# A change to a kernel

A Trainium2 kernel in raw Bass. Each change is traced through the code before it is run; then its result is given, and at the end why.

## The inputs

From the reference program:

~~~python
D_MODEL = 2048
BATCH = 1
SEQ = 256
DEPTH = 1
N_META = 16
D_MIX = D_MODEL
GLA_HEADS = 4
GLA_DK = 128
GLA_DV = 256
GLA_DK_TOT = GLA_HEADS * GLA_DK
GLA_DV_TOT = GLA_HEADS * GLA_DV
GLA_RANK = 16
GLA_TAU = 16.0
GLA_CHUNK = 64
FOX_HEADS = 8
FOX_HD = 128
FOX_W = FOX_HEADS * FOX_HD
FOX_BLOCK = 128
PAD_FRONT = FOX_BLOCK - N_META
N_GROUPS = 4
EXPERTS_PER_GROUP = 8
TOP_K = 2
D_EXPERT = 512
EPS = 1e-6
SPLIT_SIZES = (FOX_W, FOX_W, FOX_W, FOX_HEADS, GLA_DK_TOT, GLA_DK_TOT, GLA_DV_TOT, GLA_DV_TOT, GLA_RANK)
D_IN_PROJ = 3 * FOX_W + FOX_HEADS + 2 * GLA_DK_TOT + 2 * GLA_DV_TOT + GLA_RANK
kernel_name = "hymba_gla_fox_hiermoe_block"
_drawn_inputs = setup_inputs
def setup_inputs(seed: int = 0) -> dict:
    key = jax.random.key(seed)
    ks = jax.random.split(key, 20)
    nrm = jax.random.normal
    D = D_MODEL
    return {
        "x": nrm(ks[0], (BATCH, SEQ, D), jnp.float32),
        "meta_tokens": nrm(ks[1], (N_META, D), jnp.float32),
        "norm1_g": 1.0 + 0.02 * nrm(ks[2], (DEPTH, D), jnp.float32),
        "w_in": nrm(ks[3], (DEPTH, D, D_IN_PROJ), jnp.float32) * D ** -0.5,
        "b_fox_f": 3.0 + 0.1 * nrm(ks[4], (DEPTH, FOX_HEADS), jnp.float32),
        "gla_w_gate2": nrm(ks[5], (DEPTH, GLA_RANK, GLA_DK_TOT), jnp.float32) * GLA_RANK ** -0.5,
        "gla_b_gate": 0.1 * nrm(ks[6], (DEPTH, GLA_DK_TOT), jnp.float32),
        "gla_norm_g": 1.0 + 0.02 * nrm(ks[7], (DEPTH, GLA_DV), jnp.float32),
        "fox_norm_g": 1.0 + 0.02 * nrm(ks[8], (DEPTH, FOX_HD), jnp.float32),
        "w_out": nrm(ks[9], (DEPTH, D_MIX, D), jnp.float32) * D_MIX ** -0.5,
        "norm2_g": 1.0 + 0.02 * nrm(ks[10], (DEPTH, D), jnp.float32),
        "w_router_group": nrm(ks[11], (DEPTH, D, N_GROUPS), jnp.float32) * D ** -0.5,
        "b_router_group": 0.01 * nrm(ks[12], (DEPTH, N_GROUPS), jnp.float32),
        "w_router_expert": nrm(ks[13], (DEPTH, N_GROUPS, D, EXPERTS_PER_GROUP), jnp.float32) * D ** -0.5,
        "b_router_expert": 0.01 * nrm(ks[14], (DEPTH, N_GROUPS, EXPERTS_PER_GROUP), jnp.float32),
        "w_exp_gate": nrm(ks[15], (DEPTH, N_GROUPS, EXPERTS_PER_GROUP, D, D_EXPERT), jnp.float32) * D ** -0.5,
        "w_exp_up": nrm(ks[16], (DEPTH, N_GROUPS, EXPERTS_PER_GROUP, D, D_EXPERT), jnp.float32) * D ** -0.5,
        "w_exp_down": nrm(ks[17], (DEPTH, N_GROUPS, EXPERTS_PER_GROUP, D_EXPERT, D), jnp.float32) * D_EXPERT ** -0.5,
        "norm_f_g": 1.0 + 0.02 * nrm(ks[18], (D,), jnp.float32),
    }
def setup_inputs(seed=0):
    import zlib
    import numpy as np
    out = dict(_drawn_inputs(seed))
    spreads = {}
    factors = {'gla_norm_g': 3.63,
     'b_router_group': 19.363,
     'b_router_expert': 8.0,
     'norm_f_g': 8.093,
     'fox_norm_g': 4.615,
     'norm2_g': 3.414}
    for name, (base, spread) in spreads.items():
        noise = np.random.default_rng([zlib.crc32(name.encode()), seed]).standard_normal(out[name].shape)
        drawn = base * np.exp(spread * noise) if base else spread * noise
        out[name] = __import__('jax').numpy.asarray(drawn.astype(out[name].dtype))
    for name, factor in factors.items():
        out[name] = (out[name] * factor).astype(out[name].dtype)
    return out
~~~

## The kernel

This version passes the check below. Parts that the changes do not touch are left out, as marked.

~~~python
from contextlib import ExitStack
import concourse.bass as bass
from concourse import mybir
F32 = mybir.dt.float32
F32R = mybir.dt.float32r
U32 = mybir.dt.uint32
ALU = mybir.AluOpType
ACT = mybir.ActivationFunctionType
AX = mybir.AxisListType.X
P = 128
EPS = 1e-6
GLA_TAU = 16.0
# ... lines 13 to 20 left out
def hybrid_layer(nc, x, meta_tokens, norm1_g, w_in, b_fox_f, gla_w_gate2, gla_b_gate, gla_norm_g,
                 fox_norm_g, w_out, norm2_g, w_router_group, b_router_group, w_router_expert,
                 b_router_expert, w_exp_gate, w_exp_up, w_exp_down, norm_f_g, out):
    _, SEQ, D = x.shape
    META = meta_tokens.shape[0]
    L = META + SEQ
    KD = D // P
    TT = SEQ // P
# ... lines 29 to 33 left out
    G, E8 = w_router_expert.shape[1], w_router_expert.shape[3]
    E = G * E8
    FE = w_exp_gate.shape[4]
    RANK = gla_w_gate2.shape[1]
    NCH = SEQ // CHUNK
# ... lines 39 to 43 left out
    NB = GLA_BLOCKS + FOX_COLS // P
# ... lines 45 to 48 left out
    U_IN = 1
    U_OUT = U_IN + NB
    NOUT = (D // 512) * (D // 512)
    U_EXP = U_OUT + NOUT
# ... lines 53 to 55 left out
    assert KD * P == UNIT and FE == 512 and D == 2048 and 2 * RAW % SPLIT == 0
    win = w_in[0].rearrange("(p k) n -> p k n", k=KD)
# ... lines 58 to 61 left out
    with ExitStack() as ctx:
        def sem(name):
            return ctx.enter_context(nc.semaphore(name))
        class Area:
            def __init__(self, at):
                self.at = at
            def __call__(self, name, shape, dt=F32):
                size = 4
                for n in shape[1:]:
                    size *= n
                t = nc.alloc_sbuf_tensor_at(name, shape, dt, offset=self.at)
                self.at += (size + 31) // 32 * 32
                assert self.at <= SBUF_END, name
                return t
        SBUF_END = nc.sbuf_top
        keep = Area((nc.sbuf_base + 31) // 32 * 32)
        raw = [keep(f"raw{i}", [P, UNIT]) for i in range(RAW)]
        hi = [keep(f"hi{i}", [P, HALF], F32R) for i in range(SPLIT)]
        lo = [keep(f"lo{i}", [P, HALF], F32R) for i in range(SPLIT)]
        early = Area(keep.at)
        resid = keep("resid", [P, TT, D])
        keep_resid_end = keep.at
        ident = keep("ident", [P, P])
        above = keep("above", [P, P])
        chunkm = keep("chunkm", [P, P])
        ones = keep("ones", [P, P])
        rstd = keep("rstd", [P, L])
        count = keep("count", [P, CHUNK + 1])
        rowno = keep("rowno", [P, 1])
        g1 = keep("g1", [P, KD])
# ... lines 92 to 97 stand in the diff
        fbias = keep("fbias", [FH, 1])
        stat = keep("stat", [P, 8])
        stat2 = keep("stat2", [P, 8])
        ct = early("ct", [FH, 4, L])
        cq = early("cq", [P, TT, FH])
# ... lines 103 to 107 left out
        assert early.at <= keep_resid_end
        proj_area = Area(keep.at)
        proj = proj_area("proj", [P, NB, L])
        temp = Area(proj_area.at)
# ... lines 112 to 118 left out
        mtmp_area = Area(proj_area.at)
        mtmp = [mtmp_area(f"mtmp{i}", [P, SEQ]) for i in range(2)]
        xn_area = Area(keep.at)
# ... lines 122 to 124 left out
        u_area = Area(temp.at)
        uh = u_area("uh", [P, KD, L], F32R)
        ul = u_area("ul", [P, KD, L], F32R)
        head = Area(temp.at)
        sel = head("sel", [FH, FH, P])
        qs = [head(f"qs{i}", [P, SEQ]) for i in range(2)]
# ... lines 131 to 135 left out
        mix_area = Area(temp.at)
        mixh = mix_area("mixh", [P, KD, SEQ], F32R)
        mixl = mix_area("mixl", [P, KD, SEQ], F32R)
        ex = Area(keep.at)
        g2b = ex("g2b", [P, D])
        u2 = ex("u2", [P, TT, D])
# ... lines 142 to 153 left out
        for name, n in (("lg", G + E), ("gp", 8), ("gm", 8), ("gi", 8), ("ge", 8), ("oh", G), ("sel8", 8),
# ... lines 155 to 160 left out
        u2_area = Area(ex.at)
        u2h = u2_area("u2h", [P, TT, D], F32R)
        u2l = u2_area("u2l", [P, TT, D], F32R)
        ex2 = Area(u2_area.at)
        yrow = ex2("yrow", [SLOTS, D])
        ylo = ex2("ylo", [SLOTS, D])
        xs = ex2("xs", [P, KD, 2 * SLOTS], F32R)
        hs = ex2("hs", [P, FE // P, 2 * SLOTS], F32R)
        xg = ex2("xg", [P, 512])
        glo = ex2("glo", [SLOTS, FE])
# ... lines 171 to 177 stand in the diff
        scratch = nc.dram_tensor("expert_rows", [2 * SEQ, D], F32)
        bank = [ctx.enter_context(nc.psum_tensor(f"bank{i}", [P, 512], F32)) for i in range(8)]
        masks_ready = sem("masks_ready")
        a2_zero = sem("a2_zero")
        heads_consts = sem("heads_consts")
# ... lines 183 to 188 stand in the diff
        rstd_ready = sem("rstd_ready")
        raw_zero = sem("raw_zero")
        narrow_in = sem("narrow_in")
        raw_in = [sem(f"raw_in{i}") for i in range(RAW)]
        hi_ready = sem("hi_ready")
# ... lines 194 to 242 left out
        resid_ready = sem("resid_ready")
        u2_ready = sem("u2_ready")
        u2h_ready = sem("u2h_ready")
        u2l_ready = sem("u2l_ready")
        u2_t = sem("u2_t")
        u2t_a = sem("u2t_a")
        logits = sem("logits")
# ... lines 250 to 289 left out
        def hi_unit(act, c, m=0):
# ... lines 291 to 293 left out
            for s in range(2):
# ... lines 295 to 297 left out
                act.copy(hi[g % SPLIT][:, :], raw[slot(c)][:, s * HALF:(s + 1) * HALF]).then_inc(hi_ready, 1)
        def lo_unit(dve, c, m=0):
            for s in range(2):
# ... lines 301 to 304 left out
                dve.tensor_tensor(lo[g % SPLIT][:, :], raw[slot(c)][:, s * HALF:(s + 1) * HALF],
                                  hi[g % SPLIT][:, :].bitcast(F32), ALU.subtract).then_inc(lo_ready, 1)
# ... lines 307 to 328 left out
        def _(sp):
            sp.dma_start(resid[:, :, :], x[0].rearrange("(t p) d -> p t d", p=P)).then_inc(x_in, 16)
            sp.dma_start(mn[:, :], meta_tokens).then_inc(x_in, 16)
            sp.dma_start(g1[:, :], norm1_g[0].rearrange("(p k) -> p k", k=KD)).then_inc(x_in, 16)
# ... lines 333 to 348 left out
            for n in range(D // 512):
                for q in range(D // 512):
                    load_unit(sp, wout[q * 512:(q + 1) * 512, n * 512:(n + 1) * 512]
                              .rearrange("(k p) n -> p k n", p=P), U_OUT + n * (D // 512) + q)
# ... lines 353 to 368 left out
            n_rounds = sp.value_load(nrounds[0:1, 0:1], min_val=1, max_val=SEQ // SLOTS)
# ... lines 370 to 378 left out
            for t in range(TT):
                for s in range(2):
                    cols = slice(s * D // 2, (s + 1) * D // 2)
                    sp.wait_ge(out_ready, 2 * t + s + 1)
                    sp.dma_start(out_rows[:, t, cols], u2[:, t, cols]).then_inc(stored, 16)
            sp.wait_ge(stored, 16 * TT * 2)
        @block.gpsimd
        def _(pool):
            pool.memset(ones[:, :], 1.0).then_inc(masks_ready, 1)
            pool.wait_ge(masks_ready, 1)
            pool.affine_select(out=ident[:, :], in_=ones[:, 0:P], pattern=[[1, P]], compare_op=ALU.is_equal,
# ... lines 390 to 400 left out
            for dst, src in ((gbias[:, :], gla_b_gate[0].rearrange("(h p) -> p h", p=P)),
# ... lines 402 to 405 left out
                pool.dma_start(dst, src, allow_slow_non_contiguous=True).then_inc(params_in, 16)
            pool.dma_start(wr[:, :, 0:G], w_router_group[0].rearrange("(k p) n -> p k n", p=P)).then_inc(routers_in, 16)
            for g in range(G):
                pool.dma_start(wr[:, :, G + g * E8:G + (g + 1) * E8],
                               w_router_expert[0, g].rearrange("(k p) n -> p k n", p=P)).then_inc(routers_in, 16)
# ... lines 411 to 416 stand in the diff
            pool.memset(a2[1][:, :, :], 0.0).then_inc(a2_zero, 1)
            pool.wait_ge(halves_used, halves(U_OUT))
            pool.memset(sel[:, :, :], 1.0).then_inc(heads_consts, 1)
            pool.wait_ge(heads_consts, 1)
# ... lines 421 to 426 left out
            pool.dma_start(resid[:, :, :], x[0].rearrange("(t p) d -> p t d", p=P)).then_inc(x_again, 16)
            pool.wait_ge(rms_ready, 1)
            for h in range(FH):
                for t in range(TT):
                    i = TT * (GH + h) + t
                    o = proj[:, FQ + h, t * P:(t + 1) * P]
                    pool.tensor_scalar(o, o, rms[:, i:i + 1], None, ALU.mult).then_inc(on_p, 1)
            pool.wait_ge(mixl_ready, KD)
            pool.dma_start(g2b[:, :], norm2_g[0:1, :].broadcast_to([P, D])).then_inc(routers_in, 16)
# ... lines 436 to 441 left out
            pool.wait_ge(u2_ready, TT * (D // 512))
            pool.dma_start(gfb[:, :], norm_f_g.rearrange("(a d) -> a d", a=1).broadcast_to([P, D])).then_inc(routers_in, 16)
            pool.wait_ge(routed, 1)
            n_rounds = pool.value_load(nrounds[0:1, 0:1], min_val=1, max_val=SEQ // SLOTS)
            def named(n):
                pool.wait_ge(idn_ready, n + 1)
                pool.tensor_tensor(idx[:, :], idn[:, :], nil[:, :], ALU.add).then_inc(idx_ready, 1)
            def scatter(n):
# ... lines 450 to 452 left out
                pool.indirect_dma_start(scratch[:, :], bass.IndirectOffsetOnAxis(ap=idx[:, 0:1], axis=0),
                                        yrow[:, :], None, bounds_check=2 * SEQ - 1,
# ... lines 455 to 463 left out
        def _(act):
            steps = [0]
            def own(ins):
                steps[0] += 1
                ins.then_inc(act_step, 1)
                act.wait_ge(act_step, steps[0])
# ... lines 470 to 473 left out
            for k in range(KD):
# ... lines 475 to 480 left out
            own(act.activation(xjunk[:, :], resid[:, 0, :], ACT.Square, accum_out=stat[:, 0:1]))
            hi_unit(act, 2)
            own(act.activation(xjunk[:, :], resid[:, 1, :], ACT.Square, accum_out=stat[:, 1:2]))
            act.activation(xjunk[0:META, :], mn[:, :], ACT.Square, accum_out=stat[0:META, TT:TT + 1]).then_inc(sums_ready, 1)
            root(1, stat2[:, 0:TT + 1], stat[:, 0:TT + 1])
# ... lines 486 to 515 left out
            def gla_v(h):
# ... lines 517 to 519 left out
                own(act.copy(vn[0:META, 0, :], bank[3][0:META, 0:DV]))
                own(act.copy(vn[:, 1, :], bank[3][:, DV:2 * DV]))
                act.copy(vn[:, 2, :], bank[5][:, 0:DV]).then_inc(v_ready, 1)
            def gla_out(h):
                act.wait_ge(o_g, h + 1)
                o = proj[:, GV + VH * h:GV + VH * (h + 1), :].rearrange("p a l -> p (a l)")
                own(act.copy(o[:, 0:TT * DV], bank[6][:, :]))
# ... lines 527 to 550 left out
            def fox_v(h):
# ... lines 552 to 554 left out
                own(act.copy(vf[h % 2][0:META, 0, :], bank[6][0:META, 0:HD]))
                act.copy(vf[h % 2][:, 1:3, :].rearrange("p a b -> p (a b)"), bank[6][:, HD:3 * HD]).then_inc(vf_ready, 1)
            def fox_pt(h):
# ... lines 558 to 560 left out
                act.copy(pt[:, :, :].rearrange("p a b -> p (a b)"), bank[4][:, 0:3 * P]).then_inc(pt_a, 1)
# ... lines 562 to 580 left out
            for k in range(KD):
                if k < GH * VH:
                    act.wait_ge(mix_f, k + 1)
                    act.copy(mixh[:, k, :], mtmp[k % 2][:, :]).then_inc(mixh_ready, 1)
                else:
                    act.wait_ge(mix_t, k + 1)
                    act.activation(mixh[:, k, :], bank[k % 4][:, 0:SEQ], ACT.Copy,
                                   scale=fgain[:, 0:1]).then_inc(mixh_ready, 1)
            def squares(n):
                act.wait_ge(resid_ready, n + 1)
                for t in range(TT):
# ... lines 592 to 620 stand in the diff
            def gathered(q, before):
                act.wait_ge(xs_t, before + q + 1)
                act.copy(xs[:, 4 * q:4 * q + 4, :].rearrange("p k s -> p (k s)"),
                         bank[7][:, :]).then_inc(xs_ready, 1)
            def result_lo(n):
                for q in range(4):
                    act.copy(ylo[:, 512 * q:512 * (q + 1)], bank[2 + q][SLOTS:P, :]).then_inc(ylo_ready, 1)
            def gate_lo(n):
                act.copy(glo[:, :], bank[0][SLOTS:P, :]).then_inc(glo_ready, 1)
# ... lines 630 to 632 left out
            def up_lo(n):
                act.copy(ulo[:, :], bank[1][SLOTS:P, :]).then_inc(ulo_ready, 1)
            def hidden_hi(n):
                act.wait_ge(h_t, n + 1)
                act.copy(hs[:, :, 0:SLOTS], bank[1][:, 0:FE // P * SLOTS]
                         .rearrange("p (k s) -> p k s", s=SLOTS)).then_inc(hsh_ready, 1)
            act.wait_ge(routed, 1)
            n_rounds = act.value_load(nrounds[0:1, 0:1], min_val=1, max_val=SEQ // SLOTS)
# ... lines 641 to 706 left out
            for t in range(TT):
                for s in range(2):
                    cols = slice(s * D // 2, (s + 1) * D // 2)
                    act.wait_ge(summed, 2 * t + s + 1)
                    act.activation(u2[:, t, cols], resid[:, t, cols], ACT.Square,
                                   accum_out=sq2[:, t, s:s + 1]).then_inc(sums_ready, 1)
                root(4 + t, stat2[:, t:t + 1], stat[:, 2 + t:3 + t])
        @block.vector
        def _(dve):
            steps = [0]
            def own(ins):
                steps[0] += 1
                ins.then_inc(dve_step, 1)
                dve.wait_ge(dve_step, steps[0])
            def mean_eps(dst, src, n):
                dve.tensor_scalar(dst, src, 1.0 / n, EPS, ALU.mult, ALU.add).then_inc(root_in, 1)
# ... lines 723 to 725 left out
            for k in range(KD):
                dve.wait_ge(uh_ready, k + 1)
                dve.scalar_tensor_tensor(out=ul[:, k, :], in0=bank[k % 4][:, 0:L], scalar=g1[:, k:k + 1],
                                         in1=uh[:, k, :].bitcast(F32), op0=ALU.mult,
                                         op1=ALU.subtract).then_inc(ul_ready, 1)
# ... lines 731 to 733 left out
            mean_eps(stat2[:, 0:TT + 1], stat[:, 0:TT + 1], D)
            dve.wait_ge(root_out, 1)
            own(dve.reciprocal(stat2[:, 0:TT + 1], stat[:, 0:TT + 1]))
            dve.wait_ge(masks_ready, 7)
            for t in range(TT + 1):
                dve.tensor_scalar(diag[:, t, :], ident[:, :], stat2[:, t:t + 1], None, ALU.mult).then_inc(diag_ready, 1)
# ... lines 740 to 743 left out
            def proj_scaled(c, m=0):
# ... lines 745 to 747 left out
                dve.tensor_tensor(out, bank_of(c)[:, 0:L], rstd[:, :], ALU.mult).then_inc(proj_out, 1)
# ... lines 749 to 756 left out
            def gates_in():
                dve.wait_ge(params_in, 16 * 5)
                dve.wait_ge(halves_used, halves(1))
                dve.tensor_tensor(zt[:, :], bank[7][Z_AT:Z_AT + RANK, 0:L], rstd[Z_AT:Z_AT + RANK, :],
                                  ALU.mult).then_inc(z_ready, 1)
                own(dve.tensor_tensor(ct[:, 0, :], bank[7][0:FH, 0:L], rstd[0:FH, :], ALU.mult))
                own(dve.tensor_scalar(ct[:, 0, :], ct[:, 0, :], fbias[:, 0:1], None, ALU.add))
                own(dve.scalar_tensor_tensor(out=ct[:, 1, :], in0=ct[:, 0, :], scalar=-1.0, in1=ct[:, 0, :],
                                             op0=ALU.mult, op1=ALU.max))
                dve.tensor_scalar(ct[:, 0, :], ct[:, 0, :], 0.0, None, ALU.min).then_inc(fgate_d, 1)
            def fox_cumulated():
                dve.wait_ge(fgate_d, 1)
                dve.wait_ge(fgate_a, 1)
                own(dve.tensor_tensor(ct[:, 0, :], ct[:, 0, :], ct[:, 1, :], ALU.subtract))
                own(dve.tensor_tensor_scan(ct[:, 2, :], ones[0:FH, 0:1].broadcast_to([FH, L]), ct[:, 0, :], 0.0, ALU.mult, ALU.add))
                dve.tensor_scalar(ct[:, 3, :], ct[:, 2, :], -1.0, None, ALU.mult).then_inc(fgate_d, 1)
            def gla_in():
                dve.wait_ge(gates_mm, 1)
                for h in range(GH):
                    ins = dve.tensor_scalar(gt[0][:, h, :], bank[2 + h][:, 0:L], gbias[:, h:h + 1], None, ALU.add)
# ... lines 777 to 781 left out
                own(dve.scalar_tensor_tensor(out=gt[1][:, :, :], in0=gt[0][:, :, :], scalar=-1.0, in1=gt[0][:, :, :],
                                             op0=ALU.mult, op1=ALU.max))
# ... lines 784 to 787 left out
            def gla_cumulated():
                dve.wait_ge(gate_d, 1)
                dve.wait_ge(gate_a, 1)
                own(dve.tensor_tensor(gt[0][:, :, :], gt[0][:, :, :], gt[1][:, :, :], ALU.subtract))
# ... lines 792 to 794 left out
                for h in range(GH):
                    ins = dve.tensor_tensor_scan(gt[2][:, h, :], reset, gt[0][:, h, :], 0.0, ALU.mult, ALU.add)
# ... lines 797 to 801 left out
                dve.tensor_tensor(d_x, b_x[:, :, :, CHUNK - 1:CHUNK].broadcast_to(wide), b_x, ALU.subtract)\
                   .then_inc(dve_step, 1)
                steps[0] += 1
                dve.tensor_tensor(gt[0][:, :, 0:META], gt[2][:, :, META - 1:META].broadcast_to([P, GH, META]),
                                  gt[2][:, :, 0:META], ALU.subtract).then_inc(gate_d, 1)
            def gla_scaled():
                dve.wait_ge(proj_out, 2 * GH)
                dve.wait_ge(gate_a, 2)
                own(dve.scalar_tensor_tensor(out=gt[3][:, :, :], in0=proj[:, GQ:GQ + GH, :], scalar=QSCALE,
                                             in1=gt[3][:, :, :], op0=ALU.mult, op1=ALU.mult))
                dve.wait_ge(gate_a, 4)
                own(dve.tensor_tensor(gt[1][:, :, :], proj[:, GK:GK + GH, :], gt[0][:, :, :], ALU.mult))
                dve.tensor_tensor(d_x, b_x, b_x[:, :, :, CHUNK // 2:CHUNK // 2 + 1].broadcast_to(wide),
                                  ALU.subtract).then_inc(gate_d, 1)
                dve.wait_ge(fgate_t, 1)
                dve.tensor_copy(cq[:, :, :].rearrange("p t h -> p (t h)"), bank[6][:, 0:TT * FH]).then_inc(cq_ready, 1)
            def gla_scaled_middle():
                dve.wait_ge(gate_a, 5)
                q_x, k_x = proj[:, GQ:GQ + GH, META:L], proj[:, GK:GK + GH, META:L]
                dve.scalar_tensor_tensor(out=q_x, in0=q_x, scalar=QSCALE, in1=gt[2][:, :, META:L], op0=ALU.mult,
                                         op1=ALU.mult).then_inc(dve_step, 1)
                steps[0] += 1
                dve.wait_ge(gate_a, 6)
                dve.tensor_tensor(k_x, k_x, gt[0][:, :, META:L], ALU.mult).then_inc(gla_ops, 1)
# ... lines 826 to 845 left out
            def gla_states(h):
# ... lines 847 to 850 left out
                for n in range(1, NCH):
                    ins = dve.scalar_tensor_tensor(
                        out=st[:, n, :], in0=st[:, n - 1, :], scalar=dec[:, h, n - 1:n],
                        in1=upd[n], op0=ALU.mult, op1=ALU.add)
# ... lines 855 to 867 left out
            def fox_q(h):
                if h >= 2:
                    dve.wait_ge(scores_f, h - 1)
                dve.tensor_scalar(qs[h % 2][:, :], proj[:, FQ + h, META:L], QSCALE, None, ALU.mult).then_inc(q_ready, 1)
            def fox_mask(h):
# ... lines 873 to 877 left out
                own(dve.tensor_tensor(rs[:, h, 2:4], rs[:, h, 0:2], cq[:, :, h], ALU.add))
                dve.tensor_tensor(rs[:, h, 4:6], cq[:, :, h], rs[:, h, 2:4], ALU.subtract).then_inc(bias_f, 1)
# ... lines 880 to 884 left out
            def fox_out(h):
# ... lines 886 to 888 left out
                for t in range(TT):
                    ins = dve.tensor_scalar(proj[:, FQ + h, t * P:(t + 1) * P], bank[7][:, t * HD:(t + 1) * HD],
                                            rs[:, h, t:t + 1], None, ALU.mult)
# ... lines 892 to 908 left out
            own(dve.tensor_scalar(ss[:, 0:TT * GH], ss[:, 0:TT * GH], 1.0 / DV, EPS, ALU.mult, ALU.add))
# ... lines 910 to 913 left out
            for h in range(GH):
                o = proj[:, GV + VH * h:GV + VH * (h + 1), :].rearrange("p a l -> p (a l)")
                for t in range(TT):
                    dve.tensor_scalar(o[:, t * DV:(t + 1) * DV], o[:, t * DV:(t + 1) * DV],
                                      rms[:, TT * h + t:TT * h + t + 1], None, ALU.mult).then_inc(on_d, 1)
            dve.wait_ge(silu_ready, 1)
            def gated(k):
# ... lines 921 to 923 left out
                dve.scalar_tensor_tensor(out=mtmp[k % 2][:, :], in0=bank[k % 4][:, 0:SEQ],
                                         scalar=ggain[:, k % VH:k % VH + 1], in1=proj[:, GR + k, META:L],
                                         op0=ALU.mult, op1=ALU.mult).then_inc(mix_f, 1)
            gated(0)
            for k in range(KD):
# ... lines 929 to 931 left out
                if k < GH * VH:
                    dve.wait_ge(mix_f, k + 1)
                    dve.tensor_tensor(mixl[:, k, :], mtmp[k % 2][:, :], mixh[:, k, :].bitcast(F32),
                                      ALU.subtract).then_inc(mixl_ready, 1)
                else:
                    dve.scalar_tensor_tensor(out=mixl[:, k, :], in0=bank[k % 4][:, 0:SEQ], scalar=fgain[:, 0:1],
                                             in1=mixh[:, k, :].bitcast(F32), op0=ALU.mult,
                                             op1=ALU.subtract).then_inc(mixl_ready, 1)
            def residual(n):
                dve.wait_ge(halves_used, halves(U_OUT + (D // 512) * (n + 1)))
                dve.wait_ge(x_again, 16)
                for t in range(TT):
                    r = resid[:, t, 512 * n:512 * (n + 1)]
                    ins = dve.tensor_tensor(r, bank[2 * (n % 2) + t][:, :], r, ALU.add)
# ... lines 946 to 948 left out
                ins.then_inc(resid_ready, 1)
            for c in range(U_OUT + 2, U_EXP):
                lo_unit(dve, c)
                if (c - U_OUT) % 4 == 1 and c - U_OUT > 4:
                    residual((c - U_OUT) // 4 - 1)
            residual(D // 512 - 1)
            dve.wait_ge(quarters_sq, D // 512)
            own(dve.tensor_reduce(stat[:, 0:TT], sq2[:, :, :], AX, ALU.add))
# ... lines 957 to 973 stand in the diff
                                      0.0, None, ALU.mult))
            dve.wait_ge(logits, 1)
# ... lines 976 to 982 stand in the diff
                own(dve.max_index(gix[:, t, :], rt["gm"][:, t, :], rt["gp"][:, t, :]))
            dve.tensor_scalar(esum[:, 0:TT], rt["gm"][:, :, 0], -1.0, None, ALU.mult).then_inc(route_d, 1)
            own(dve.tensor_copy(rt["gi"][:, :, :], gix[:, :, :]))
            own(dve.tensor_tensor(rt["oh"][:, :, :], count[:, None, 0:G].broadcast_to([P, TT, G]),
                                  rt["gi"][:, :, 0:1].broadcast_to([P, TT, G]), ALU.is_equal))
            own(dve.tensor_tensor(rt["t32"][:, :, :].rearrange("p t (g e) -> p t g e", g=G),
                                  lg[:, :, G:].rearrange("p t (g e) -> p t g e", g=G),
                                  rt["oh"][:, :, :, None].broadcast_to([P, TT, G, E8]), ALU.mult))
            own(dve.tensor_reduce(rt["sel8"][:, :, :], rt["t32"][:, :, :].rearrange("p t (g e) -> p t e g", g=G),
# ... lines 992 to 997 stand in the diff
            own(dve.tensor_tensor(rt["pe"][:, :, :], rt["pe"][:, :, :],
                                  esum[:, 12:14][:, :, None].broadcast_to([P, TT, 8]), ALU.mult))
            for t in range(TT):
                own(dve.max(rt["top"][:, t, :], rt["pe"][:, t, :]))
                own(dve.max_index(tix[:, t, :], rt["top"][:, t, :], rt["pe"][:, t, :]))
            own(dve.tensor_copy(rt["ti"][:, :, :], tix[:, :, :]))
            own(dve.scalar_tensor_tensor(out=rt["eid"][:, :, :], in0=rt["gi"][:, :, 0:1].broadcast_to([P, TT, 2]),
                                         scalar=float(E8), in1=rt["ti"][:, :, 0:2], op0=ALU.mult, op1=ALU.add))
            for k in range(2):
                ins = dve.tensor_tensor(rt[f"m{k}"][:, :, :], count[:, None, 0:E].broadcast_to([P, TT, E]),
                                        rt["eid"][:, :, k:k + 1].broadcast_to([P, TT, E]), ALU.is_equal)
                if k == 0:
                    ins.then_inc(dve_step, 1)
# ... lines 1011 to 1016 stand in the diff
                own(dve.scalar_tensor_tensor(out=key[:, t, 0:E], in0=bank[6][:, 64 * t:64 * t + E], scalar=1.0,
                                             in1=rt["mm"][:, t, :], op0=ALU.add, op1=ALU.mult))
            own(dve.tensor_reduce(esum[:, 18:19], bank[6][:, 2 * 64:2 * 64 + E], AX, ALU.max))
            own(dve.tensor_scalar(rounds[:, :], limit[:, :], esum[:, 18:19], None, ALU.is_lt))
            own(dve.tensor_reduce(esum[:, 19:20], rounds[:, :], AX, ALU.add))
# ... lines 1022 to 1029 left out
            def results(n, quarters):
                for q in quarters:
                    dve.wait_ge(ylo_ready, 4 * n + q + 1)
                    s = slice(512 * q, 512 * (q + 1))
                    dve.tensor_tensor(yrow[:, s], bank[2 + q][0:SLOTS, :], ylo[:, s], ALU.add).then_inc(y_ready, 1)
            def gate_sum(n):
                dve.wait_ge(glo_ready, n + 1)
                dve.tensor_tensor(gsum[:, :], bank[0][0:SLOTS, :], glo[:, :], ALU.add).then_inc(gsum_ready, 1)
            def hidden(n):
                dve.wait_ge(ulo_ready, n + 1)
                dve.tensor_tensor(usum[:, :], bank[1][0:SLOTS, :], ulo[:, :], ALU.add).then_inc(usum_ready, 1)
                dve.wait_ge(silu_e, n + 1)
                dve.wait_ge(usum_ready, n + 1)
                dve.tensor_tensor(gsum[:, :], glo[:, :], usum[:, :], ALU.mult).then_inc(h_ready, 1)
            def hidden_lo(n):
                dve.wait_ge(hsh_ready, n + 1)
                dve.tensor_tensor(hs[:, :, SLOTS:2 * SLOTS], bank[1][:, 0:FE // P * SLOTS]
                                  .rearrange("p (k s) -> p k s", s=SLOTS),
                                  hs[:, :, 0:SLOTS].bitcast(F32), ALU.subtract).then_inc(hsl_ready, 1)
            def slots_rows(n):
                dve.wait_ge(idn_mm, n + 1)
# ... lines 1051 to 1056 stand in the diff
                                          float(k * SEQ + t * P) - BIG, None, ALU.add))
                own(dve.tensor_scalar(rt["t32"][:, t, :], rt["m1"][:, t, :], esum[:, 21 + 2 * t:22 + 2 * t], None, ALU.mult))
                own(dve.scalar_tensor_tensor(out=rowid[:, t, 0:E], in0=rt["m0"][:, t, :],
                                             scalar=esum[:, 20 + 2 * t:21 + 2 * t], in1=rt["t32"][:, t, :],
                                             op0=ALU.mult, op1=ALU.add))
            dve.memset(empty[:, :], BIG).then_inc(rows_ready, 1)
            dve.wait_ge(rows_ready, 1)
            with dve.Fori(0, n_rounds) as r:
# ... lines 1065 to 1094 left out
                        hidden_lo(E * r + E - 1)
                dve.wait_ge(idx_ready, E * r + E)
                results(E * r + E - 1, range(4))
                dve.wait_ge(xg_mm, 4 * (E + 1) * r + 4 * (E + 1))
                dve.wait_ge(pick_ready, (E + 1) * r + E + 1)
# ... lines 1100 to 1106 stand in the diff
                                  esum[:, 16:18][:, :, None].broadcast_to([P, TT, 2]), ALU.mult))
            own(dve.tensor_tensor(cw[:, :, :], cw[:, :, :],
                                  esum[:, 10:12][:, :, None].broadcast_to([P, TT, 2]), ALU.mult))
            for t in range(TT):
                dve.wait_ge(yk_in[t], 16 * 2)
                for s in range(2):
                    cols = slice(s * D // 2, (s + 1) * D // 2)
                    own(dve.scalar_tensor_tensor(out=resid[:, t, cols], in0=yk[:, t, 0, cols], scalar=cw[:, t, 0:1],
                                                 in1=resid[:, t, cols], op0=ALU.mult, op1=ALU.add))
                    dve.scalar_tensor_tensor(out=resid[:, t, cols], in0=yk[:, t, 1, cols], scalar=cw[:, t, 1:2],
                                             in1=resid[:, t, cols], op0=ALU.mult, op1=ALU.add).then_inc(summed, 1)
            for t in range(TT):
                dve.wait_ge(sums_ready, 1 + 2 * (t + 1))
                own(dve.tensor_tensor(stat2[:, 6 + t:7 + t], sq2[:, t, 0:1], sq2[:, t, 1:2], ALU.add))
                mean_eps(stat2[:, t:t + 1], stat2[:, 6 + t:7 + t], D)
                dve.wait_ge(root_out, 4 + t)
                own(dve.reciprocal(stat2[:, 4 + t:5 + t], stat[:, 2 + t:3 + t]))
                for s in range(2):
                    cols = slice(s * D // 2, (s + 1) * D // 2)
                    dve.scalar_tensor_tensor(out=u2[:, t, cols], in0=resid[:, t, cols], scalar=stat2[:, 4 + t:5 + t],
                                             in1=gfb[:, cols], op0=ALU.mult, op1=ALU.mult).then_inc(out_ready, 1)
        @block.tensor
        def _(pe):
            pe.wait_ge(masks_ready, 7)
            pe.wait_ge(x_in, 48)
            for k in range(KD):
# ... lines 1133 to 1135 left out
                pe.transpose(o[:, 0:META], mn[:, k::KD], ident[0:META, 0:META])
                for t in range(TT):
                    ins = pe.transpose(o[:, META + t * P:META + (t + 1) * P], resid[:, t, k::KD], ident[:, :])
                ins.then_inc(xt_ready, 1)
            def block_unit(c, m=0, out=None):
                for s in range(2):
                    pe.wait_ge(lo_ready, halves(c, m) + s + 1)
                    h, l = hi[(2 * c + s) % SPLIT], lo[(2 * c + s) % SPLIT]
                    for kk in range(KD // 2):
                        k = KD // 2 * s + kk
                        pe.matmul(out, part(h, kk, P), uh[:, k, :], start=(k == 0), stop=False)
                        pe.matmul(out, part(h, kk, P), ul[:, k, :], start=False, stop=False)
                        ins = pe.matmul(out, part(l, kk, P), uh[:, k, :], start=False, stop=(k == KD - 1))
                    ins.then_inc(halves_used, 1)
            pe.wait_ge(ul_ready, KD)
# ... lines 1151 to 1167 left out
            def tokens(t):
                return slice(META + t * P, META + (t + 1) * P)
            def gla_first(h):
# ... lines 1171 to 1180 left out
                pe.transpose(bank[4][0:META, 0:P], gt[1][:, h, 0:META], ident[:, :])
                for t in range(TT):
                    pe.transpose(bank[4][:, (t + 1) * P:(t + 2) * P], gt[1][:, h, tokens(t)], ident[:, :])
                for i in range(VH):
                    v = GV + VH * h + i
                    pe.transpose(bank[3][0:META, i * P:(i + 1) * P], proj[:, v, 0:META], ident[:, :])
                    pe.transpose(bank[3][:, DV + i * P:DV + (i + 1) * P], proj[:, v, tokens(0)], ident[:, :])
                    ins = pe.transpose(bank[5][:, i * P:(i + 1) * P], proj[:, v, tokens(1)], ident[:, :])
                ins.then_inc(kv_t, 1)
            def gla_update(h):
# ... lines 1191 to 1195 left out
                for n in range(NCH):
                    rows = slice(0, META) if n == 0 else slice((n - 1) % 2 * CHUNK, ((n - 1) % 2 + 1) * CHUNK)
# ... lines 1198 to 1201 left out
            def gla_output(h):
# ... lines 1203 to 1206 left out
                for t in range(TT):
                    o = bank[6][:, t * DV:(t + 1) * DV]
                    pe.matmul(o, a2[h % 2][:, t, :], vn[:, 1 + t, :], start=True, stop=False, skip_group_check=True)
                    for i in range(2):
                        n = 2 * t + i
                        cols = slice(META + n * CHUNK, META + (n + 1) * CHUNK)
# ... lines 1213 to 1221 left out
            def fox_gates_t():
                pe.wait_ge(fgate_d, 2)
                for t in range(TT):
                    ins = pe.transpose(bank[6][:, t * FH:(t + 1) * FH], ct[:, 2, META + t * P:META + (t + 1) * P],
                                       ident[0:FH, 0:FH])
# ... lines 1227 to 1240 left out
            def fox_scores(h):
# ... lines 1242 to 1254 left out
                pe.transpose(bank[6][0:META, 0:HD], proj[:, FV + h, 0:META], ident[:, :])
                for t in range(TT):
                    ins = pe.transpose(bank[6][:, (t + 1) * HD:(t + 2) * HD], proj[:, FV + h, tokens(t)], ident[:, :])
                ins.then_inc(vf_t, 1)
            def fox_transpose(h):
# ... lines 1260 to 1263 left out
                for t in range(TT):
                    pe.transpose(bank[5][0:META, t * P:(t + 1) * P], pr[:, t, 0:META], ident[:, :])
                pe.transpose(bank[4][:, 0:P], pr[:, 0, tokens(0)], ident[:, :])
                pe.transpose(bank[4][:, P:2 * P], pr[:, 1, tokens(0)], ident[:, :])
                pe.transpose(bank[4][:, 2 * P:3 * P], pr[:, 1, tokens(1)], ident[:, :]).then_inc(p_t, 1)
# ... lines 1269 to 1292 left out
            for k in range(KD):
# ... lines 1294 to 1299 left out
                    pe.wait_ge(on_d, TT * (h + 1))
                else:
                    src = [proj[:, FQ + k - GH * VH, t * P:(t + 1) * P] for t in range(TT)]
                    pe.wait_ge(on_p, TT * (k - GH * VH + 1))
# ... lines 1304 to 1309 stand in the diff
                    pe.wait_ge(resid_ready, n - 1)
                for q in range(D // 512):
                    c = U_OUT + n * (D // 512) + q
                    for kk in range(4):
# ... lines 1314 to 1316 left out
                        for t in range(TT):
                            o = bank[2 * (n % 2) + t][:, :]
                            cols = slice(t * P, (t + 1) * P)
                            pe.matmul(o, mixh[:, k, cols], part(h, kk % 2, 512), start=(k == 0), stop=False)
                            pe.matmul(o, mixl[:, k, cols], part(h, kk % 2, 512), start=False, stop=False)
                            ins = pe.matmul(o, mixh[:, k, cols], part(l, kk % 2, 512), start=False,
# ... lines 1323 to 1351 stand in the diff
            pe.matmul(bank[6][:, 64:64 + E], above[:, :], mm[:, 1, :], start=True, stop=False)
            pe.matmul(bank[6][:, 64:64 + E], ones[:, 0:P], mm[:, 0, :], start=False, stop=True)
            for t in range(TT):
                ins = pe.matmul(bank[6][:, 128:128 + E], ones[:, 0:P], mm[:, t, :], start=(t == 0), stop=(t == TT - 1))
            ins.then_inc(ranks, 1)
            def pick_rows(q, before, b=6):
                if q and b == 6:
                    pe.wait_ge(xg_ready, before + q)
                for first, u in ((SLOTS, u2h), (0, u2l)):
# ... lines 1361 to 1365 left out
            def gather(q, before):
# ... lines 1367 to 1369 left out
                for kk in range(4):
                    ins = pe.transpose(bank[7][:, kk * 2 * SLOTS:(kk + 1) * 2 * SLOTS], xg[:, kk * P:(kk + 1) * P],
                                       ident[:, :])
                ins.then_inc(xs_t, 1)
            def expert_unit(c, m, outs, lhs, first, last):
                for i, (o, k) in enumerate(zip(outs, lhs)):
                    g = 2 * c + i // 2
                    if i % 2 == 0:
                        pe.wait_ge(lo_ready, halves(c, m) + i // 2 + 1)
                    pe.matmul(o[:, :], k, part(hi[g % SPLIT], i % 2, 512), start=first(i), stop=False)
# ... lines 1380 to 1386 stand in the diff
                expert_unit(c + q, m, [bank[w]] * 4, [xs[:, 4 * q + i, :] for i in range(4)],
                            lambda i: q == 0 and i == 0, lambda i: q == 3 and i == 3)
            def down(c, m):
                for q in range(4):
# ... lines 1391 to 1403 left out
            def hidden_t(n):
                pe.wait_ge(h_ready, n + 1)
                for k in range(FE // P):
                    ins = pe.matmul(bank[1][:, k * SLOTS:(k + 1) * SLOTS], gsum[:, k * P:(k + 1) * P],
                                    ident[0:SLOTS, 0:SLOTS], start=True, stop=True)
                ins.then_inc(h_t, 1)
            def hidden_split(n):
                pe.wait_ge(hsh_ready, n + 1)
                pe.wait_ge(hsl_ready, n + 1)
            with pe.Fori(0, n_rounds) as r:
# ... lines 1414 to 1419 stand in the diff
                    if q + 1 < 4:
                        gather(q + 1, 4 * (E + 1) * r)
                    pe.wait_ge(xs_ready, 4 * (E + 1) * r + q + 1)
                    gate_or_up(0, q, U_EXP, m)
# ... lines 1424 to 1445 left out
_INS = ['x', 'meta_tokens', 'norm1_g', 'w_in', 'b_fox_f', 'gla_w_gate2', 'gla_b_gate', 'gla_norm_g',
        'fox_norm_g', 'w_out', 'norm2_g', 'w_router_group', 'b_router_group', 'w_router_expert',
# ... lines 1448 to 1464 left out
~~~

## The check

Each version is built for the chip and then run in the instruction-level simulator with its race detector on. The run must end, and the outputs must be finite and agree with the reference within bounds. A version can fail by a data race, a semaphore race, a deadlock, NaN or inf, wrong values, a read of memory that it has not written, or a refusal by the build. The simulator fills memory that was never written with NaN and refuses most reads of bytes that still belong to an earlier tile.

## Change 1, to the kernel above

~~~diff
--- before.py
+++ after.py
@@ -92,6 +92,7 @@
         wr = keep("wr", [P, KD, G + E])
         br = keep("br", [P, G + E])
         gbias = keep("gbias", [P, GH])
+        g2 = keep("g2", [P, KD])
         ggain = keep("ggain", [P, VH])
         fgain = keep("fgain", [P, 1])
         wgate2 = keep("wgate2", [RANK, GH * P])
@@ -171,7 +172,7 @@
         gsum = ex2("gsum", [SLOTS, FE])
         ulo = ex2("ulo", [SLOTS, FE])
         usum = ex2("usum", [SLOTS, FE])
-        u2t = Area(u2_area.at)("u2t", [P, KD, SEQ])
+        u2t = Area(u2_area.at - 4 * TT * D)("u2t", [P, KD, SEQ])
         fin = Area(ex.at)
         yk = fin("yk", [P, TT, 2, D])
         gfb = Area(keep.at)("gfb", [P, D])
@@ -183,6 +184,7 @@
         x_again = sem("x_again")
         params_in = sem("params_in")
         routers_in = sem("routers_in")
+        wr_ready = sem("wr_ready")
         x_in = sem("x_in")
         diag_ready = sem("diag_ready")
         rstd_mm = sem("rstd_mm")
@@ -411,6 +413,11 @@
             pool.dma_start(br[:, 0:G], b_router_group[0:1, :].broadcast_to([P, G])).then_inc(routers_in, 16)
             pool.dma_start(br[:, G:G + E], b_router_expert[0].rearrange("(a g) e -> a (g e)", a=1)
                            .broadcast_to([P, E])).then_inc(routers_in, 16)
+            pool.dma_start(g2[:, :], norm2_g[0].rearrange("(k p) -> p k", p=P),
+                           allow_slow_non_contiguous=True).then_inc(routers_in, 16)
+            pool.wait_ge(routers_in, 16 * (G + 4))
+            pool.tensor_tensor(wr[:, :, :], wr[:, :, :], g2[:, :, None].broadcast_to([P, KD, G + E]),
+                               ALU.mult).then_inc(wr_ready, 1)
             pool.wait_ge(xt_ready, KD)
             pool.wait_ge(sums_ready, 1)
             pool.memset(a2[0][:, :, :], 0.0).then_inc(a2_zero, 1)
@@ -592,29 +599,36 @@
                     ins = act.activation(u2[:, t, 512 * n:512 * (n + 1)], resid[:, t, 512 * n:512 * (n + 1)],
                                          ACT.Square, accum_out=sq2[:, t, n:n + 1])
                 ins.then_inc(quarters_sq, 1)
+            def resid_t(n):
+                for i in (2 * n, 2 * n + 1):
+                    act.wait_ge(u2_t, i + 1)
+                    act.copy(u2t[:, 2 * i:2 * i + 2, :].rearrange("p k l -> p (k l)"),
+                             bank[4 + i % 2][:, :]).then_inc(u2t_a, 1)
             for c in range(U_OUT + 2, U_EXP):
                 hi_unit(act, c)
                 if (c - U_OUT) % 4 == 2 and c - U_OUT > 4:
                     squares((c - U_OUT) // 4 - 1)
+                if (c - U_OUT) % 4 == 3 and c - U_OUT > 8:
+                    resid_t((c - U_OUT) // 4 - 2)
+            resid_t(D // 512 - 2)
             squares(D // 512 - 1)
             root(3, stat2[:, 0:TT], stat[:, 0:TT])
-            for i in range(KD // 2):
-                act.wait_ge(u2_t, i + 1)
-                act.copy(u2t[:, 2 * i:2 * i + 2, :].rearrange("p k l -> p (k l)"), bank[i % 4][:, :]).then_inc(u2t_a, 1)
-                if i % 4 == 3:
-                    t = i // 4
-                    act.wait_ge(u2_ready, TT * (D // 512))
-                    act.copy(u2h[:, t, :], u2[:, t, :]).then_inc(u2h_ready, 1)
+            resid_t(D // 512 - 1)
             act.wait_ge(route_d, 1)
             for t in range(TT):
                 ins = act.activation(rt["ge"][:, t, :], rt["gp"][:, t, :], ACT.Exp, bias=esum[:, t:t + 1],
                                      accum_out=esum[:, 2 + t:3 + t])
             ins.then_inc(route_a, 1)
+            act.wait_ge(logits, 1)
             act.wait_ge(route_d, 2)
             for t in range(TT):
                 ins = act.activation(rt["pe"][:, t, :], rt["sel8"][:, t, :], ACT.Exp, bias=esum[:, 4 + t:5 + t],
                                      accum_out=esum[:, 6 + t:7 + t])
             ins.then_inc(route_a, 1)
+            for n in range(D // 512):
+                act.wait_ge(u2_ready, TT * (n + 1))
+                for t in range(TT):
+                    act.copy(u2h[:, t, 512 * n:512 * (n + 1)], u2[:, t, 512 * n:512 * (n + 1)]).then_inc(u2h_ready, 1)
             def picked_rows(q, before, b=6):
                 act.wait_ge(xg_mm, before + q + 1)
                 act.copy(xg[:, :], bank[b][:, :]).then_inc(xg_ready, 1)
@@ -957,17 +971,19 @@
             mean_eps(stat2[:, 0:TT], stat[:, 0:TT], D)
             dve.wait_ge(root_out, 3)
             own(dve.reciprocal(stat2[:, 0:TT], stat[:, 0:TT]))
-            dve.wait_ge(routers_in, 16 * (G + 4))
-            for n in range(D // 512):
+            dve.wait_ge(routers_in, 16 * (G + 5))
+            def normed(n):
                 s = slice(512 * n, 512 * (n + 1))
                 for t in range(TT):
                     dve.scalar_tensor_tensor(out=u2[:, t, s], in0=resid[:, t, s], scalar=stat2[:, t:t + 1],
                                              in1=g2b[:, s], op0=ALU.mult, op1=ALU.mult).then_inc(u2_ready, 1)
-            for t in range(TT):
-                dve.wait_ge(u2h_ready, t + 1)
-                dve.wait_ge(u2_ready, TT * (D // 512))
-                dve.tensor_tensor(u2l[:, t, :], u2[:, t, :], u2h[:, t, :].bitcast(F32),
-                                  ALU.subtract).then_inc(u2l_ready, 1)
+            def normed_lo(n):
+                s = slice(512 * n, 512 * (n + 1))
+                dve.wait_ge(u2h_ready, TT * (n + 1))
+                dve.wait_ge(u2_ready, TT * (n + 1))
+                for t in range(TT):
+                    dve.tensor_tensor(u2l[:, t, s], u2[:, t, s], u2h[:, t, s].bitcast(F32),
+                                      ALU.subtract).then_inc(u2l_ready, 1)
             dve.wait_ge(masks_ready, 7)
             for first in (0, 2 * SLOTS):
                 own(dve.tensor_scalar(pick[:, :, first:first + SLOTS], count[:, None, 0:SLOTS].broadcast_to([P, TT, SLOTS]),
@@ -976,7 +992,8 @@
             dve.wait_ge(masks_ready, 15)
             lg = rt["lg"]
             for t in range(TT):
-                own(dve.tensor_tensor(lg[:, t, :], bank[4 + t][:, 0:G + E], br[:, :], ALU.add))
+                own(dve.scalar_tensor_tensor(out=lg[:, t, :], in0=bank[6 + t][:, 0:G + E], scalar=stat2[:, t:t + 1],
+                                             in1=br[:, :], op0=ALU.mult, op1=ALU.add))
             own(dve.tensor_copy(rt["gp"][:, :, 0:G], lg[:, :, 0:G]))
             for t in range(TT):
                 own(dve.max(rt["gm"][:, t, :], rt["gp"][:, t, :]))
@@ -992,6 +1009,7 @@
                                   AX, ALU.add))
             own(dve.tensor_reduce(esum[:, 8:10], rt["sel8"][:, :, :], AX, ALU.max))
             dve.tensor_scalar(esum[:, 4:6], esum[:, 8:10], -1.0, None, ALU.mult).then_inc(route_d, 1)
+            normed(0)
             dve.wait_ge(route_a, 2)
             own(dve.reciprocal(esum[:, 10:12], esum[:, 2:4]))
             own(dve.reciprocal(esum[:, 12:14], esum[:, 6:8]))
@@ -1011,6 +1029,8 @@
                     steps[0] += 1
             own(ins)
             dve.tensor_tensor(rt["mm"][:, :, :], rt["m0"][:, :, :], rt["m1"][:, :, :], ALU.add).then_inc(route_d, 1)
+            for n in range(1, D // 512):
+                normed(n)
             dve.wait_ge(ranks, 1)
             dve.wait_ge(route_d, 3)
             for t in range(TT):
@@ -1051,6 +1071,8 @@
                 dve.tensor_tensor(idn[:, :], bank[7][0:SLOTS, 0:1], empty[0:SLOTS, :], ALU.add).then_inc(idn_ready, 1)
             n_rounds = dve.value_load(nrounds[0:1, 0:1], min_val=1, max_val=SEQ // SLOTS)
             picked(0)
+            for n in range(D // 512):
+                normed_lo(n)
             for t in range(TT):
                 for k in range(2):
                     own(dve.tensor_scalar(esum[:, 20 + 2 * t + k:21 + 2 * t + k], rowno[:, :],
@@ -1100,7 +1122,7 @@
                 dve.tensor_scalar(key[:, :, :], key[:, :, :], -float(SLOTS), None, ALU.add).then_inc(key_moved, 1)
                 dve.wait_ge(key_moved, r + 1)
                 picked(0)
-            dve.wait_ge(routers_in, 16 * (G + 5))
+            dve.wait_ge(routers_in, 16 * (G + 6))
             own(dve.tensor_tensor(esum[:, 14:16], rt["top"][:, :, 0], rt["top"][:, :, 1], ALU.add))
             own(dve.reciprocal(esum[:, 16:18], esum[:, 14:16]))
             own(dve.tensor_tensor(cw[:, :, :], rt["top"][:, :, 0:2],
@@ -1304,6 +1326,25 @@
                 for t in range(TT):
                     ins = pe.transpose(bank[k % 4][:, t * P:(t + 1) * P], src[t], ident[:, :])
                 ins.then_inc(mix_t, 1)
+            def resid_blocks(n):
+                pe.wait_ge(resid_ready, n + 1)
+                for i in (2 * n, 2 * n + 1):
+                    if i >= 2:
+                        pe.wait_ge(u2t_a, i - 1)
+                    for j in range(2):
+                        for t in range(TT):
+                            k = 2 * i + j
+                            ins = pe.transpose(bank[4 + i % 2][:, j * SEQ + t * P:j * SEQ + (t + 1) * P],
+                                               resid[:, t, k * P:(k + 1) * P], ident[:, :])
+                    ins.then_inc(u2_t, 1)
+            def some_logits(n):
+                pe.wait_ge(wr_ready, 1)
+                pe.wait_ge(u2t_a, 2 * n + 2)
+                for k in range(4 * n, 4 * n + 4):
+                    for t in range(TT):
+                        ins = pe.matmul(bank[6 + t][:, 0:G + E], u2t[:, k, t * P:(t + 1) * P], wr[:, k, :],
+                                        start=(k == 0), stop=(k == KD - 1))
+                return ins
             pe.wait_ge(mixl_ready, KD)
             for n in range(D // 512):
                 if n >= 2:
@@ -1323,29 +1364,12 @@
                                             stop=(k == KD - 1))
                         if kk % 2 == 1:
                             ins.then_inc(halves_used, 1)
-            pe.wait_ge(resid_ready, D // 512)
-            pe.wait_ge(routers_in, 16 * (G + 4))
-            def some_logits(i):
-                pe.wait_ge(u2t_a, i + 1)
-                for k in (2 * i, 2 * i + 1):
-                    for t in range(TT):
-                        ins = pe.matmul(bank[4 + t][:, 0:G + E], u2t[:, k, t * P:(t + 1) * P], wr[:, k, :],
-                                        start=(k == 0), stop=(k == KD - 1))
-                return ins
-            for i in range(KD // 2):
-                pe.wait_ge(u2_ready, TT * (i // 2 + 1))
-                if i >= 4:
-                    pe.wait_ge(u2t_a, i - 3)
-                for j in range(2):
-                    for t in range(TT):
-                        k = 2 * i + j
-                        ins = pe.transpose(bank[i % 4][:, j * SEQ + t * P:j * SEQ + (t + 1) * P],
-                                           u2[:, t, k * P:(k + 1) * P], ident[:, :])
-                ins.then_inc(u2_t, 1)
-                if i >= 2:
-                    some_logits(i - 2)
-            some_logits(KD // 2 - 2)
-            some_logits(KD // 2 - 1).then_inc(logits, 1)
+                    if n and q == 2:
+                        resid_blocks(n - 1)
+                    if n and q == 3:
+                        some_logits(n - 1)
+            resid_blocks(D // 512 - 1)
+            some_logits(D // 512 - 1).then_inc(logits, 1)
             pe.wait_ge(route_d, 3)
             mm = rt["mm"]
             pe.matmul(bank[6][:, 0:E], above[:, :], mm[:, 0, :], start=True, stop=True)
@@ -1380,7 +1404,6 @@
                     ins = pe.matmul(o[:, :], k, part(lo[g % SPLIT], i % 2, 512), start=False, stop=last(i))
                     if i % 2 == 1:
                         ins.then_inc(halves_used, 1)
-            pe.wait_ge(u2l_ready, TT)
             pe.wait_ge(routed, 1)
             n_rounds = pe.value_load(nrounds[0:1, 0:1], min_val=1, max_val=SEQ // SLOTS)
             def gate_or_up(w, q, c, m):
@@ -1414,6 +1437,7 @@
                 pe.wait_ge(pick_ready, (E + 1) * r + 1)
                 m = 2 * E * r
                 for q in range(4):
+                    pe.wait_ge(u2l_ready, TT * (q + 1))
                     pick_rows(q, 4 * (E + 1) * r, 2 + q)
                 gather(0, 4 * (E + 1) * r)
                 for q in range(4):
~~~

### Trace

1. The hunks in order.
- `g2` `[P, KD]` is added to `keep`, 64 bytes per partition.
- `u2t` moves down by `4 * TT * D` = 16384 bytes, onto the range of `u2l`.
- Semaphore `wr_ready` is added.
- Pool loads `g2`, waits `routers_in`, and multiplies `wr` in place by `g2`.
- Act gains `resid_t(n)`, which copies banks 4 and 5 into `u2t` inside the out-projection loop. The old transpose copies go, and the `u2h` copies move after the routing.
- DVE splits `normed` from `normed_lo`, takes logits from banks 6 and 7 with scale `stat2`, and `routers_in` thresholds rise by one DMA.
- PE gains `resid_blocks(n)` and `some_logits(n)` inside the out-projection. The old transpose and logit block goes, and the `u2l_ready` wait moves into the round loop.

2. `g2` layout. `norm2_g[0].rearrange("(k p) -> p k", p=P)` matches `wr`'s `"(k p) n -> p k n"`. The multiply reads `wr` and `g2`, both SBUF, on Pool, which is legal. The awaited DMAs are 1 + G for `wr`, 2 for `br` and 1 for `g2`, so G + 4, and `16 * (G + 4)` is their full sum. The later `g2b` DMA comes after this wait in Pool's program, so it cannot fill the count. This closes.

3. Logit algebra. The logits of `resid * stat2 * g2` equal `stat2[token] * (resid @ (g2 * wr))`. The row scale is applied by `scalar=stat2[:, t:t + 1]`, with tokens on partitions. `br` is added after scaling. The only PSUM input is `bank[6 + t]`. The algebra closes.

4. The counts of `u2_t` and `u2t_a`. `resid_blocks(n)` raises `u2_t` twice, for i = 2n and 2n + 1. `resid_t(n)` raises `u2t_a` twice. `some_logits(n)` waits `u2t_a >= 2n + 2`, that is, for all of `resid_t(n)`. The totals agree, so the question is whether each wait can be met where it stands.

5. Positions on PE, with units numbered u = `c - U_OUT` = 4n + q.
- After unit 6 (n = 1, q = 2): `resid_blocks(0)` waits `resid_ready >= 1`. i = 0 and 1 have no `u2t_a` wait. `u2_t` reaches 2.
- After unit 7 (n = 1, q = 3): `some_logits(0)` waits `u2t_a >= 2`.
- Only then does PE start unit 8.

6. Positions on Act. The loop runs u = 2 to 15, and each trip begins with `hi_unit(act, c)`. The condition is `(c - U_OUT) % 4 == 3 and c - U_OUT > 8`.
- u = 3 and u = 7 fail `> 8`.
- u = 11 is the first hit, and the argument is 11 // 4 - 2 = 0, so `resid_t(0)` runs there.
- u = 15 gives `resid_t(1)`, and `resid_t(2)` follows the loop.
So PE's wait after unit 7 is met only after Act has split units 8, 9, 10 and 11.

7. Can Act split unit 11 while PE has used only units 0 to 7? Each unit has two halves in `hi[g % SPLIT]`. PE reads them as `hi[(2 * c + s) % SPLIT]` in projection and as `h`, `l` in the out-projection. Holding units 8 to 11 unread needs eight halves, so `SPLIT >= 8`. A smaller ring makes `hi_unit` reuse a slot whose half PE has not read. The waits of `hi_unit` and the value of `SPLIT` are left out, so the space must decide.

8. Space for `SPLIT >= 8`, in bytes per partition. `KD * P == UNIT` gives UNIT 2048, so a raw tile is 8192. A half is 1024 elements, so each `hi` and each `lo` is 4096.
- `SPLIT` = 8 takes 65536. `2 * RAW % SPLIT == 0` forces RAW to a multiple of 4, at least 32768. The sum is 98304. `SPLIT` = 9 needs RAW 9, and 10 needs RAW 5; both take more.
- `keep` otherwise: `resid` 16384, four masks 2048, `rstd` 1088, `count` 288, `wr` 2304, `br` 160, `wgate2` 2048 and small tiles, about 24700.
- Above `keep`: `g2b` 8192 and `u2` 16384, then the routing tiles. The named `rt` tiles come to about 1900, and `pick` with three groups of SLOTS = 64 over TT = 2 takes 1536, so at least 3400. Then `u2h` and `u2l` take 32768, `yrow`, `ylo` and `xs` 24576, `hs` and `xg` 4096, and `glo`, `gsum`, `ulo`, `usum` 8192. The sum is about 97600.
- The total is about 220600. The Trainium skill's SBUF page gives about 208 KiB usable after the descriptor scratch, 212992.
The excess is over 7 KiB, so `SPLIT >= 8` does not fit if the allocator's top is that figure. `SPLIT` = 4 (RAW 2, 4 or 6) or 6 (RAW 3 or 6) fits. Starting the loops at `U_OUT + 2` also fits two units of lead, as with `SPLIT` = 4.

9. The run with `SPLIT` = 4. PE finishes unit 7, raises `halves_used`, and stops at `u2t_a >= 2`. DVE passes `lo_unit` for 8 and 9 and runs `residual(1)`, whose wait on units 0 to 7 is met. Act splits units 8 and 9. `hi_unit` for unit 10 reuses the halves of unit 8, which PE has not read. PE reads unit 8 only after `some_logits(0)`, which waits for `resid_t(0)`, which stands behind `hi_unit` for 11. The cycle is closed: PE on `u2t_a`, Act on slots that PE frees. With `SPLIT` = 6 Act stops at unit 11, whose halves wait for unit 8, and the result is the same.

10. Does another engine raise `u2t_a`? The only increment printed is in `resid_t`. No other route opens.

11. If the ring did hold eight halves, is `u2t` safe? `some_logits(1)` after unit 11 forces `resid_t(1)` before n = 3 starts. It writes `u2t` k = 4 to 7, ending at `ex.at` + 24576. With `ex.at` at least `keep` + 24576 + 3400, the end is about `keep` + 52550. `proj` takes 48 * 272 * 4 = 52224, so `mixh` starts at `keep` + 52224. The copy would overwrite the start of `mixh[:, 0, :]`, which n = 3 still reads. On that branch the values would be wrong, so it gives no pass either, provided `pick` lies in `ex`, whose lines are left out.

12. Banks. The out-projection uses `bank[2 * (n % 2) + t]`, that is, 0 to 3, while the transposes use 4 and 5 and the logits 6 and 7. Only the logits accumulate in 6 and 7 until they are read. The ranks then write bank 6 after `route_d >= 3`, which follows the logit reads on DVE. This closes.

13. Later parts. `normed_lo(n)` waits `u2h_ready >= TT * (n + 1)`, and Act's `u2h` copies wait `u2_ready`. Act reaches them after its routing exponentials, and `normed(0)` to `normed(3)` precede `normed_lo` on DVE. `u2l` reuses `u2t` only after the logits have been consumed. No fault is met there.

14. Ranking. The earliest fault is the cycle at PE's `some_logits(0)` after unit 7. It holds on every schedule whenever `SPLIT` is below 8, which the space sum supports. The overwrite of `mixh` could be met only with a larger ring. The forecast is a hang.

Verdict before the run: it deadlocks (chance of passing: 4 in 100).

### Result

The version deadlocked.

~~~text
DeadlockException: Deadlock detected!
simulate(): machine quiescent with 43 timeline(s) still parked — deadlock:
  core 0 I-1337: parked on SemWait { wait: SyncWait { sync_type: semaphore, id: 121, ant_name: Some("halves_used"), wait_mode: sem_ge_imm, wait_value: Some(115), wait_reg: None }, receive_overhead_ns: 8 }
  core 0 I-2723: parked on SemWait { wait: SyncWait { sync_type: semaphore, id: 119, ant_name: Some("hi_ready"), wait_mode: sem_ge_imm, wait_value: Some(119), wait_reg: None }, receive_overhead_ns: 11 }
  core 0 I-329: parked on SemWait { wait: SyncWait { sync_type: semaphore, id: 120, ant_name: Some("lo_ready"), wait_mode: sem_ge_imm, wait_value: Some(120), wait_reg: None }, receive_overhead_ns: 0 }
  core 0 I-5985: parked on SemWait { wait: SyncWait { sync_type: semaphore, id: 174, ant_name: Some("u2t_a"), wait_mode: sem_ge_imm, wait_value: Some(2), wait_reg: None }, receive_overhead_ns: 29 }
[cut]
~~~

## Trying a fix

Step 9 found this cycle. `u2t_a` at 2 is PE in `some_logits(0)`. With NB 48, 114 halves are used through unit 7. The `halves_used` wait for 115 and `hi_ready` for 119 fit Act and DVE at unit 10, likely `SPLIT` 4. `resid_t(0)` must precede unit 10's split.

~~~diff
--- before.py
+++ after.py
@@ -173,5 +173,5 @@
         ulo = ex2("ulo", [SLOTS, FE])
         usum = ex2("usum", [SLOTS, FE])
-        u2t = Area(u2_area.at - 4 * TT * D)("u2t", [P, KD, SEQ])
+        u2t = Area(ex.at)("u2t", [P, KD, SEQ])
         fin = Area(ex.at)
         yk = fin("yk", [P, TT, 2, D])
@@ -609,7 +609,6 @@
                 if (c - U_OUT) % 4 == 2 and c - U_OUT > 4:
                     squares((c - U_OUT) // 4 - 1)
-                if (c - U_OUT) % 4 == 3 and c - U_OUT > 8:
-                    resid_t((c - U_OUT) // 4 - 2)
-            resid_t(D // 512 - 2)
+                if (c - U_OUT) % 4 == 3 and c - U_OUT > 4:
+                    resid_t((c - U_OUT) // 4 - 1)
             squares(D // 512 - 1)
             root(3, stat2[:, 0:TT], stat[:, 0:TT])
~~~

`resid_t(0)` to `resid_t(2)` now follow splits 7, 11 and 15; each needs only unit 6, 10 or 14 used, so the cycle opens. Step 11's overlap risk is removed by placing `u2t` on `u2h`, inside dead `proj` unless the routing tiles exceed 11264 bytes. The existing `logits` wait precedes the `u2h` copies. Total space is unchanged. The remaining risk is a left-out wait or a fault hidden until now; a pass is likely. Chance of passing: 84 in 100.

The patched version passed the check.

The run confirms that the deadlock is gone; the patched version was not run on a chip. The patch cures the cycle and keeps the transposes and logits inside the out-projection loop. "must precede unit 10's split" is too strong: moving PE's `some_logits(0)` and `some_logits(1)` two units later would also open the cycle. "each needs only unit 6, 10 or 14 used" leaves out `pe.wait_ge(resid_ready, n + 1)`. The `u2t` move rests on left-out tile sizes, and no run tested it alone.

## Why change 1 failed

The rule comes from the code: PE may not wait for `u2t_a` before it frees the `hi` halves that Act needs first. Before the change the transposes and logits stood after the out-projection loops, so no such wait held back a half. The wait of `hi_unit` stands in left-out lines, but the parked wait for `halves_used` at 115 is the one that unit 10's first half needs in a ring of four. A chip would hang too, since the semaphore waits themselves form the cycle; the Trainium skill's hang page lists unsatisfiable waits as a cause.

The trace in hindsight. Steps 5 to 7 and step 9 decided it. Two claims are false.

The first is in step 8: "6 (RAW 3 or 6) fits". `SPLIT` 6 with RAW 6 takes 49152 + 49152 = 98304, the very sum rejected for eight halves; RAW 3 fits by that estimate. Steps 7 and 8 put a space estimate in place of the left-out value of `SPLIT`; the message's 119 − 115 = 4 supports `SPLIT` = 4.

The second is in step 11: "so `mixh` starts at `keep` + 52224". `mixh` starts at `temp.at`, which left-out lines can advance. `mtmp` takes the 2048 bytes from `proj_area.at` and is in use while `mixh` is filled, so in a kernel that passes `mixh` starts at `keep` + 54272 or later. The end of about `keep` + 52550 does not reach it, and the overwrite is not shown; it rested also on unseen `ex` tiles and on a larger ring. The patched version moved `u2t` as well, so its pass does not tell whether the old place was safe.

To carry over. When work is inserted into a pipelined loop that runs on two engines, write each wait and its producer against the same unit number and check that nothing before the producer needs a ring slot that the waiting engine frees only after its wait.
